# A change to a kernel

A Trainium2 kernel in raw Bass. Each change is traced through the code before it is run; then its result is given, and at the end why.

## The inputs

From the reference program:

~~~python
D_MODEL = 1024
BATCH = 1
SEQ = 512
DEPTH = 2
HEAD_DIM = 64
N_A_LAYERS = DEPTH // 2
N_B_LAYERS = DEPTH - N_A_LAYERS
FOX_HEADS = D_MODEL // HEAD_DIM
SWA_Q_HEADS = D_MODEL // HEAD_DIM
SWA_KV_HEADS = SWA_Q_HEADS // 8
SWA_GROUP = SWA_Q_HEADS // SWA_KV_HEADS
WINDOW = 128
Q_BLOCK = 128
D_FF = 4 * D_MODEL
N_BUCKETS = 32
REL_MAX_DIST = 128
NORM_EPS = 1e-6
kernel_name = "yoco_fox_swa_sink_hybrid"
_drawn_inputs = setup_inputs
def setup_inputs(seed: int = 0) -> dict:
    key = jax.random.key(seed)
    ks = jax.random.split(key, 20)
    f32 = jnp.float32
    hw = FOX_HEADS * HEAD_DIM
    qw = SWA_Q_HEADS * HEAD_DIM
    kvw = SWA_KV_HEADS * HEAD_DIM
    def nrm(k, shape, fan_in):
        return jax.random.normal(k, shape, f32) * (fan_in ** -0.5)
    def gain(k, shape):
        return 1.0 + 0.05 * jax.random.normal(k, shape, f32)
    return {
        "x": jax.random.normal(ks[0], (BATCH, SEQ, D_MODEL), f32),
        "g_attn": gain(ks[1], (DEPTH, D_MODEL)),
        "g_mlp": gain(ks[2], (DEPTH, D_MODEL)),
        "w_in_a": nrm(ks[3], (N_A_LAYERS, D_MODEL, 3 * hw + FOX_HEADS), D_MODEL),
        "b_f": 3.0 + 0.5 * jax.random.normal(ks[4], (N_A_LAYERS, FOX_HEADS), f32),
        "gq_a": gain(ks[5], (N_A_LAYERS, HEAD_DIM)),
        "gk_a": gain(ks[6], (N_A_LAYERS, HEAD_DIM)),
        "w_out_a": nrm(ks[7], (N_A_LAYERS, hw, D_MODEL), hw),
        "g_kv": gain(ks[8], (D_MODEL,)),
        "w_kv": nrm(ks[9], (D_MODEL, 2 * kvw), D_MODEL),
        "gk_b": gain(ks[10], (HEAD_DIM,)),
        "w_q_b": nrm(ks[11], (N_B_LAYERS, D_MODEL, qw), D_MODEL),
        "gq_b": gain(ks[12], (N_B_LAYERS, HEAD_DIM)),
        "sinks": 0.5 * jax.random.normal(ks[13], (N_B_LAYERS, SWA_Q_HEADS), f32),
        "rel_bias": 0.2 * jax.random.normal(ks[14], (N_BUCKETS, SWA_Q_HEADS), f32),
        "w_out_b": nrm(ks[15], (N_B_LAYERS, qw, D_MODEL), qw),
        "w_up": nrm(ks[16], (DEPTH, D_MODEL, D_FF), D_MODEL),
        "w_down": nrm(ks[17], (DEPTH, D_FF, D_MODEL), D_FF),
    }
def setup_inputs(seed=0):
    import zlib
    import numpy as np
    out = dict(_drawn_inputs(seed))
    spreads = {}
    factors = {'gq_a': 3.57,
     'gk_a': 3.5,
     'g_kv': 5.081,
     'gk_b': 8.0,
     'gq_b': 8.0,
     'sinks': 64.0,
     'rel_bias': 3.375}
    for name, (base, spread) in spreads.items():
        noise = np.random.default_rng([zlib.crc32(name.encode()), seed]).standard_normal(out[name].shape)
        drawn = base * np.exp(spread * noise) if base else spread * noise
        out[name] = __import__('jax').numpy.asarray(drawn.astype(out[name].dtype))
    for name, factor in factors.items():
        out[name] = (out[name] * factor).astype(out[name].dtype)
    return out
~~~

## The kernel

This version passes the check below. Parts that the changes do not touch are left out, as marked.

~~~python
from contextlib import ExitStack
import numpy as np
import concourse.bass as bass
from concourse import mybir
ALU = mybir.AluOpType
ACT = mybir.ActivationFunctionType
F32 = mybir.dt.float32
F32R = mybir.dt.float32r
AX_X = mybir.AxisListType.X
P = 128
D = 1024
T = 512
HD = 64
HEADS = 16
PAIRS = HEADS // 2
F = 4 * D
KC = D // P
TB = T // P
FH = F // 2 // P
WINDOW = 128
N_BUCKETS = 32
# ... lines 22 to 24 left out
UNIT = 2048
U_V = 0
U_PAIR = 4
# ... lines 28 to 33 left out
FILL_V, FILL_ATTN0, FILL_OUT_A, FILL_MLP0, FILL_KV, FILL_Q, FILL_OUT_B, FILL_MLP1 = range(8)
GAIN = {FILL_V: 0, FILL_ATTN0: 0, FILL_Q: 1, FILL_MLP0: 2, FILL_MLP1: 3, FILL_KV: 4}
C_IDENT, C_BLK, C_OND = 0, 128, 256
C_TEMP = 384
C_ANTI, C_ONES, C_MASKA, C_MASKT, C_HOT, C_NEG = 384, 512, 640, 768, 896, 1280
C_ALL = 1664
# ... lines 40 to 60 left out
def build(nc, x, g_attn, g_mlp, w_in_a, b_f, gq_a, gk_a, w_out_a, g_kv, w_kv, gk_b,
          w_q_b, gq_b, sinks, rel_bias, w_out_b, w_up, w_down, consts, out):
    with ExitStack() as ctx:
# ... lines 64 to 75 left out
        def sem(name):
            return ctx.enter_context(nc.semaphore(name))
        hT = sb("hT", [P, KC, T])
        xn_hi = sb("xn_hi", [P, KC, T], F32R)
        xn_lo = sb("xn_lo", [P, KC, T], F32R)
        stage = sb("stage", [P, 2, UNIT])
        w_hi = sb("w_hi", [P, 2, UNIT], F32R)
        w_lo = sb("w_lo", [P, 2, UNIT], F32R)
# ... lines 84 to 86 left out
        rst = sb("rst", [P, 2, T])
# ... lines 88 to 96 left out
        gains = sb("gains", [P, 44])
        half_gains = sb("half_gains", [P, 4])
        bf = sb("bf", [P, 1])
# ... lines 100 to 102 left out
        rel = sb("rel", [P, HEADS])
        v_rst = sb("v_rst", [P, TB])
        area = cursor[0]
        KB = 1024
# ... lines 107 to 114 left out
        x_in = at("x_in", [P, TB, D], F32, area)
        ctemp = at("ctemp", [P, C_ALL - C_TEMP], F32, area + 16 * KB)
        g_in = at("g_in", [16, P], F32, area + 25 * KB)
        g_in2 = at("g_in2", [28, P], F32, area + 26 * KB)
        ext_sb = at("ext_sb", [HEADS, 384], F32, area + 46 * KB)
        v_all = at("v_all", [P, PAIRS, TB, P], F32, area)
# ... lines 121 to 126 left out
        ct = at("ct", [P, 4, T], F32, area + 46 * KB)
        diag = at("diag", [P, 2, T], F32R, area + 46 * KB)
        raw = at("raw", [P, 2, T], F32, area + 70 * KB)
        fox_sq_hi = at("fox_sq_hi", [P, T], F32R, area + 66 * KB)
        fox_sq_lo = at("fox_sq_lo", [P, T], F32R, area + 68 * KB)
        wf = at("wf", [P, KC, P], F32, area + 54 * KB)
        wf_hi = at("wf_hi", [P, KC, P], F32R, area + 58 * KB)
        wf_lo = at("wf_lo", [P, KC, P], F32R, area + 62 * KB)
        hk_hi = at("hk_hi", [P, HEADS, 2 * WINDOW], F32R, area)
        hk_lo = at("hk_lo", [P, HEADS, 2 * WINDOW], F32R, area + 16 * KB)
        v_t = at("v_t", [P, T], F32, area + 44 * KB)
        q_rst = at("q_rst", [P, T], F32, area + 32 * KB)
        swa_sq_hi = at("swa_sq_hi", [P, T], F32R, area + 40 * KB)
        swa_sq_lo = at("swa_sq_lo", [P, T], F32R, area + 42 * KB)
        q_rec = at("q_rec", [P, T], F32, area + 38 * KB)
        q_raw = at("q_raw", [P, 2, T], F32, area + 34 * KB)
        swa_p = at("swa_p", [P, 2, 896], F32, area + 48 * KB)
        swa_vx = at("swa_vx", [P, 2, TB, 192], F32, area + 55 * KB)
        q_hl = at("q_hl", [P, 2, T], F32R, area + 61 * KB)
        kd_hi = at("kd_hi", [P, 2, T], F32R, area + 65 * KB)
        kd_lo = at("kd_lo", [P, 2, T], F32R, area + 69 * KB)
        swa_diag = at("swa_diag", [P, 2, T], F32R, area + 73 * KB)
        psink = [at("psink0", [P, T], F32, sq_off + 2 * KB), at("psink1", [P, T], F32, rst_off + 2 * KB)]
        ident = kept[:, C_IDENT:C_IDENT + P]
        blk = kept[:, C_BLK:C_BLK + P]
        ones_d = kept[:, C_OND:C_OND + P]
        ps = ctx.enter_context(nc.psum_tensor("ps", [P, 8, T], F32))
# ... lines 154 to 159 stand in the diff
        landed = [sem("landed0"), sem("landed1")]
        w_hi_ready = sem("w_hi_ready")
        w_lo_ready = sem("w_lo_ready")
        w_used = sem("w_used")
        constants_ready = sem("constants_ready")
        gains_turned = sem("gains_turned")
        bias_row_made = sem("bias_row_made")
        bias_row_ready = sem("bias_row_ready")
        bias_row_stored = sem("bias_row_stored")
        hank_landed = sem("hank_landed")
        x_turned = sem("x_turned")
        h_written = sem("h_written")
        norm_squared = sem("norm_squared")
        norm_accumulated = sem("norm_accumulated")
        norm_summed = sem("norm_summed")
        norm_refined = sem("norm_refined")
# ... lines 176 to 178 left out
        xn_hi_ready = sem("xn_hi_ready")
        xn_ready = sem("xn_ready")
        v_rstd_turned = sem("v_rstd_turned")
        v_rstd_ready = sem("v_rstd_ready")
        v_chunk_used = sem("v_chunk_used")
        v_stored = sem("v_stored")
# ... lines 185 to 188 left out
        gate_scalar_step = sem("gate_scalar_step")
# ... lines 190 to 240 left out
        swa_recip_step = sem("swa_recip_step")
        swa_recip_refined = sem("swa_recip_refined")
        swa_v_ready = sem("swa_v_ready")
        swa_out_stored = sem("swa_out_stored")
        u_ready = sem("u_ready")
        r_made = sem("r_made")
        r_hi_ready = sem("r_hi_ready")
        r_lo_ready = sem("r_lo_ready")
        fin_ready = sem("fin_ready")
        fin_turned = sem("fin_turned")
        out_copied = sem("out_copied")
        out_stored = [sem("out_stored0"), sem("out_stored1")]
        def after(eng, s, count):
# ... lines 254 to 260 stand in the diff
        def _(sp):
            def slot_free(u):
                after(sp, w_lo_ready, u - 1)
            def load(u, s, src, **shape):
                slot_free(u)
                dst = stage[:, s, :].rearrange("p (k n) -> p k n", **shape)
# ... lines 267 to 279 stand in the diff
                    sp.dma_start(g_in2[0:16, :], g_mlp.rearrange("l (k p) -> (l k) p", p=P)).then_inc(small_landed, 16)
                    sp.dma_start(g_in2[16:24, :], g_kv.rearrange("(k p) -> k p", p=P)).then_inc(small_landed, 16)
                    for n, g in enumerate((gq_a[0], gk_a[0], gq_b[0], gk_b)):
                        sp.dma_start(g_in2[24 + n:25 + n, :].rearrange("o (t d) -> o t d", t=2),
                                     g[None, None, :].to_broadcast([1, 2, HD])).then_inc(small_landed, 16)
                    sp.wait_ge(wf_zero, 2)
                    sp.dma_start(bf[0:HEADS, :], b_f[0].rearrange("(h o) -> h o", o=1)).then_inc(wf_landed, 16)
                    sp.dma_start(wf[:, :, 0:HEADS], w_in[:, :, 3 * D:3 * D + HEADS]).then_inc(wf_landed, 16)
            def load_pair(i, s):
                slot_free(U_PAIR + i)
                dst = stage[:, s, :].rearrange("p (t k n) -> p t k n", t=2, k=KC)
                for t in range(2):
                    sp.dma_start(dst[:, t], w_in[:, :, bass.ds(i * P + t * D, P)]).then_inc(landed[s], 16)
            with sp.Fori(0, PAIRS // 2) as i:
                for j in range(2):
                    load_pair(2 * i + j, (U_PAIR + j) % 2)
            def load_out(which, w):
                src = w.rearrange("(k p) n -> p k n", p=P)
                with sp.Fori(0, 2) as i:
                    for j in range(2):
                        u = U_OUT[which] + j
                        load(u + 2 * i, u % 2, src[:, :, bass.ds(i * 512 + 256 * j, 256)], k=KC)
            def load_mlp(d):
                layer, half = d // 2, d % 2
                up = w_up[layer].rearrange("(k p) n -> p k n", p=P)
                with sp.Fori(0, 4) as i:
# ... lines 306 to 315 left out
            sp.wait_ge(xn_ready, KC * (FILL_OUT_A + 1))
            sp.wait_ge(bias_row_stored, 16)
            hank_src = bass.AP(ext.tensor, 0, [[1, P], [384, HEADS], [1, 2 * WINDOW]])
            sp.dma_start(hank[:], hank_src).then_inc(hank_landed, 16)
            load_mlp(1)
            load(U_KV, U_KV % 2, w_kv.rearrange("(k p) n -> p k n", p=P), k=KC)
            wq = w_q_b[0].rearrange("(k p) n -> p k n", p=P)
            for v in range(4):
                load(U_Q + v, (U_Q + v) % 2, wq[:, :, 256 * v:256 * v + 256], k=KC)
# ... lines 325 to 327 left out
            dst = out[0].rearrange("(b p) n -> p b n", p=P)
            for n in range(KC):
                sp.wait_ge(out_copied, n + 1)
                sp.dma_start(dst[:, :, n * P:(n + 1) * P], out_sb[:, n % 2]).then_inc(out_stored[n % 2], 16)
            for s in range(2):
                sp.wait_ge(out_stored[s], 16 * KC // 2)
        @block.gpsimd
        def _(pool):
            nc.gpsimd.memset(wf[:], 0.0).then_inc(wf_zero, 1)
            def low(u, s):
                pool.wait_ge(w_hi_ready, u + 1)
                for q in range(4):
                    c = slice(q * UNIT // 4, (q + 1) * UNIT // 4)
                    ins = nc.gpsimd.tensor_tensor(w_lo[:, s, c], stage[:, s, c], w_hi[:, s, c].bitcast(F32),
                                                  ALU.subtract)
                ins.then_inc(w_lo_ready, 1)
            def low_squares(lo, hi, t, ready, count, split):
                pool.wait_ge(ready, count)
# ... lines 346 to 352 stand in the diff
                fox_squares(i, 0)
                low(U_PAIR + i + 1, s)
                fox_squares(i, 1)
            fox_step(1, 0)
            with pool.Fori(1, PAIRS // 2) as t:
                fox_step(2 * t, 1)
                fox_step(2 * t + 1, 0)
            low(U_PAIR + PAIRS + 1, 1)
            with pool.Fori((U_PAIR + PAIRS + 2) // 2, (U_Q + 1) // 2) as i:
                low(2 * i, 0)
                low(2 * i + 1, 1)
            low(U_Q + 1, (U_Q + 1) % 2)
            pool.wait_ge(hankel_hi_ready, 1)
            for half in range(2):
                heads = slice(half * HEADS // 2, (half + 1) * HEADS // 2)
                nc.gpsimd.tensor_tensor(hk_lo[:, heads, :], hank[:, heads, :], hk_hi[:, heads, :].bitcast(F32),
                                        ALU.subtract).then_inc(hankel_lo_ready, 1)
                if half == 0:
                    low(U_Q + 2, (U_Q + 2) % 2)
            for j in range(PAIRS - 2):
                low_squares(swa_sq_lo, swa_sq_hi, 0, swa_squared, j + 4, swa_squares_split)
                if j % 2 == 1:
                    u = U_Q + 3 + j // 2
                    low(u, u % 2)
            u = U_Q + PAIRS // 2 + 2
            low(u, u % 2)
            assert (u + 1) % 2 == 0
            with pool.Fori((u + 1) // 2, N_UNITS // 2) as i:
                low(2 * i, 0)
                low(2 * i + 1, 1)
            low(N_UNITS - 1, 0)
        @block.scalar
        def _(act):
            def split(count, u, s):
                act.wait_ge(landed[s], 16 * count)
                after(act, w_used, u - 1)
                nc.scalar.activation(w_hi[:, s, :], stage[:, s, :], ACT.Copy).then_inc(w_hi_ready, 1)
            act.preload_act_table_set("natural_log_exp_and_others")
            act.dma_start(g_in[:], g_attn.rearrange("l (k p) -> (l k) p", p=P)).then_inc(gain_landed, 16)
            def norm_square(q, h_base, c, slot):
                act.wait_ge(h_written, h_base + c + 1)
                after(act, norm_accumulated, 9 * q + c if not (q == 0 and isinstance(c, int) and c < 2) else 0)
                src = hT[:, bass.ds(c, 1), :].rearrange("p a n -> p (a n)")
                nc.scalar.activation(sqt[:, slot, :], src, ACT.Square).then_inc(norm_squared, 1)
            def norm_rstd(q):
                act.wait_ge(norm_summed, q + 1)
                nc.scalar.activation(rst[:, 0, :], ps[:, 7, :], ACT.Ln, bias=EPS).then_inc(norm_ln_step, 1)
                act.wait_ge(norm_ln_step, 2 * q + 1)
                nc.scalar.activation(rst[:, 0, :], rst[:, 0, :], ACT.Exp, scale=-0.5).then_inc(norm_ln_step, 1)
                act.wait_ge(norm_ln_step, 2 * q + 2)
                nc.scalar.activation(sqt[:, 0, :], rst[:, 0, :], ACT.Square).then_inc(norm_rstd_ready, 1)
# ... lines 404 to 411 stand in the diff
                                         scale=gains[:, c:c + 1]).then_inc(xn_hi_ready, 1)
            def h_hi(fill, h_base, c):
                act.wait_ge(h_written, h_base + c + 1)
                src = hT[:, bass.ds(c, 1), :].rearrange("p a n -> p (a n)")
# ... lines 416 to 436 stand in the diff
            act.dma_start(ext, ext_sb[:]).then_inc(bias_row_stored, 16)
            split(2 + 2, 4, 0)
            fill_hi()
# ... lines 440 to 446 stand in the diff
            nc.scalar.activation(ct[:, 1, :], ct[:, 1, :], ACT.Exp, scale=-1.0).then_inc(gate_scalar_step, 1)
            act.wait_ge(gate_scalar_step, 3)
            nc.scalar.activation(ct[:, 1, :], ct[:, 1, :], ACT.Ln, bias=1.0).then_inc(gate_scalar_step, 1)
            def fox_square(i, t):
                if t == 0:
                    act.wait_ge(fox_q_projected, i + 1)
                else:
                    act.wait_ge(w_used, U_PAIR + i + 1)
                after(act, fox_normed, 2 * i - 1 + t)
                nc.scalar.activation(raw[:, t, :], ps[:, t, :], ACT.Copy)
                ins = nc.scalar.activation(sqt[:, t, :], ps[:, t, :], ACT.Square)
                if not (isinstance(i, int) and i == 0):
                    after(act, fox_summed, 2 * i + t)
                    ins = nc.scalar.activation(fox_sq_hi[:], ps[:, t, :], ACT.Square)
                ins.then_inc(fox_squared, 1)
            def fox_rstd(i, t):
                act.wait_ge(fox_summed, 2 * i + t + 1)
                nc.scalar.activation(rst[:, t, :], ps[:, t, :], ACT.Ln, bias=EPS).then_inc(fox_ln_step, 1)
                act.wait_ge(fox_ln_step, 4 * i + 2 * t + 1)
                nc.scalar.activation(rst[:, t, :], rst[:, t, :], ACT.Exp, scale=-0.5).then_inc(fox_ln_step, 1)
                act.wait_ge(fox_ln_step, 4 * i + 2 * t + 2)
                nc.scalar.activation(sqt[:, t, :], rst[:, t, :], ACT.Square).then_inc(fox_rstd_ready, 1)
            def fox_hi(i):
                act.wait_ge(fox_normed, 2 * i + 2)
                for e in range(2):
                    after(act, fox_scores_done, 2 * i - 1 + e)
                    own = slice(64 * e, 64 * e + 64)
                    nc.scalar.activation(qk_hi[own, :, e, :], qkn[own], ACT.Copy).then_inc(fox_hi_ready, 1)
            def fox_cross(i):
                for e in range(2):
                    own, other = slice(64 * e, 64 * e + 64), slice(64 - 64 * e, 128 - 64 * e)
                    nc.scalar.activation(qk_x[own, 0, e, :], qkn[own, 0, :], ACT.Copy)
                    nc.scalar.activation(qk_x[other, 1, e, :], qkn[own, 1, :], ACT.Copy).then_inc(fox_cross_ready, 1)
# ... lines 480 to 490 left out
            def reciprocal(dst, den, done, n):
                nc.scalar.activation(dst, den, ACT.Ln).then_inc(done, 1)
                act.wait_ge(done, 2 * n + 1)
                nc.scalar.activation(dst, dst, ACT.Exp, scale=-1.0).then_inc(done, 1)
# ... lines 495 to 519 left out
            def out_hi(which, ready, c):
                act.wait_ge(ready, 2 * c + 2)
                nc.scalar.activation(o_hi[which][:, c, :], o_t[:, c, :], ACT.Copy).then_inc(xn_hi_ready, 1)
# ... lines 523 to 633 left out
            nc.scalar.activation(hk_hi[:], hank[:], ACT.Copy).then_inc(hankel_hi_ready, 1)
# ... lines 635 to 667 left out
            for n in range(KC):
# ... lines 669 to 671 left out
                if n >= 1:
# ... lines 673 to 675 left out
                    nc.scalar.activation(out_sb[:, turn_out % 2], ps[:, 6 + turn_out % 2, :].rearrange(
                        "p (b n) -> p b n", b=TB), ACT.Copy).then_inc(out_copied, 1)
            act.wait_ge(fin_turned, KC)
            act.wait_ge(out_stored[1], 16 * (KC // 2 - 1))
            nc.scalar.activation(out_sb[:, 1], ps[:, 7, :].rearrange("p (b n) -> p b n", b=TB),
                                 ACT.Copy).then_inc(out_copied, 1)
        @block.vector
        def _(dve):
            V = nc.vector
            nc.vector.memset(bf[:], 0.0).then_inc(wf_zero, 1)
# ... lines 686 to 691 left out
            def newton(square, mean_square, y, refined, count):
                V.scalar_tensor_tensor(out=square, in0=mean_square, scalar=EPS, in1=square, op0=ALU.add,
                                       op1=ALU.mult).then_inc(refined, 1)
                dve.wait_ge(refined, count - 1)
                V.scalar_tensor_tensor(out=y, in0=square, scalar=-3.0, in1=y, op0=ALU.add,
                                       op1=ALU.mult).then_inc(refined, 1)
# ... lines 698 to 701 left out
            dve.wait_ge(gains_turned, 1)
            V.tensor_copy(gains[:, 0:16], ps[:, 7, 0:16]).then_inc(constants_ready, 1)
            acc_zero()
            def x_hat_chunk(c):
                V.scalar_tensor_tensor(out=x_hat[:, c, :], in0=hT[:, c, :], scalar=-0.5, in1=rst[:, 0, :],
                                       op0=ALU.mult, op1=ALU.mult).then_inc(xhat_ready, 1)
            def h_lo(fill, c):
                dve.wait_ge(xn_hi_ready, KC * fill + c + 1)
                one = [t[:, bass.ds(c, 1), :].rearrange("p a n -> p (a n)") for t in (hT, xn_hi, xn_lo)]
                V.scalar_tensor_tensor(out=one[2], in0=one[0], scalar=gains[:, bass.ds(8 * GAIN[fill] + c, 1)],
                                       in1=one[1].bitcast(F32), op0=ALU.mult, op1=ALU.subtract).then_inc(xn_ready, 1)
            def out_lo(which, fill, c):
                dve.wait_ge(xn_hi_ready, KC * fill + c + 1)
                V.tensor_tensor(o_lo[which][:, c, :], o_t[:, c, :], o_hi[which][:, c, :].bitcast(F32),
                                ALU.subtract).then_inc(xn_ready, 1)
            for c in range(KC):
                dve.wait_ge(x_turned, c + 1)
                V.tensor_copy(hT[:, c, :], ps[:, c, :]).then_inc(h_written, 1)
                if c >= 1:
                    h_lo(FILL_V, c - 1)
            h_lo(FILL_V, KC - 1)
            for c in range(KC):
                norm_add(0, c, c % 2)
            dve.wait_ge(bias_row_made, 1)
            V.tensor_tensor(ext_sb[:], ps[0:HEADS, 6, 0:384], ctemp[0:HEADS, C_NEG - C_TEMP:C_NEG - C_TEMP + 384],
                            ALU.add).then_inc(bias_row_ready, 1)
# ... lines 728 to 735 stand in the diff
            V.tensor_scalar(nsink[:], sinkb[:], -1.0, None, ALU.mult).then_inc(constants_ready, 1)
            dve.wait_ge(wf_landed, 32)
            V.tensor_copy(wf_hi[:], wf[:]).then_inc(wf_split, 1)
            dve.wait_ge(wf_split, 1)
            V.tensor_tensor(wf_lo[:], wf[:], wf_hi[:].bitcast(F32), ALU.subtract).then_inc(wf_split, 1)
            dve.wait_ge(ctemp_landed, 16)
            for dst, src in ((ident_r, ident), (blk_r, blk), (anti_r, C_ANTI), (ones_r, C_ONES), (maskA_r, C_MASKA), (maskT_r, C_MASKT)):
                if isinstance(src, int):
                    src = ctemp[:, src - C_TEMP:src - C_TEMP + P]
# ... lines 745 to 768 stand in the diff
                ins = V.tensor_copy(qk_hi[rows, 0, e, :].rearrange("p (b n) -> p b n", b=TB),
                                    ctemp[rows, None, C_ONES - C_TEMP:C_ONES - C_TEMP + P].to_broadcast([64, TB, P]))
            ins.then_inc(ones_ready, 1)
            dve.wait_ge(bias_row_stored, 16)
            V.memset(ct[:, 3, :], 1.0).then_inc(gate_vector_step, 1)
            dve.wait_ge(gate_scalar_step, 4)
            V.scalar_tensor_tensor(out=ct[:, 1, :], in0=ct[:, 0, :], scalar=0.0, in1=ct[:, 1, :],
                                   op0=ALU.min, op1=ALU.subtract).then_inc(gate_vector_step, 1)
            dve.wait_ge(gate_vector_step, 2)
            V.tensor_tensor_scan(out=ct[:, 2, :], data0=ct[:, 3, :], data1=ct[:, 1, :], initial=0.0,
                                 op0=ALU.mult, op1=ALU.subtract).then_inc(gate_vector_step, 1)
            dve.wait_ge(gate_vector_step, 3)
            V.tensor_copy(c_split[0:32, :], ct[0:32, 2, :]).then_inc(gate_vector_step, 1)
            dve.wait_ge(gate_vector_step, 4)
            V.tensor_tensor(c_split[32:64, :], ct[0:32, 2, :], c_split[0:32, :].bitcast(F32),
                            ALU.subtract).then_inc(gate_vector_step, 1)
            dve.wait_ge(gate_vector_step, 5)
            def fox_c(i):
                for e in range(2):
                    after(dve, fox_scores_done, 2 * i - 1 + e)
                    V.tensor_scalar(qk_hi[64 - 64 * e:128 - 64 * e, 1, e, :], c_split[:].bitcast(F32),
                                    pick[:, bass.ds(2 * i + e, 1)], None, ALU.mult).then_inc(fox_c_ready, 1)
            def fox_vx(i):
                after(dve, fox_out_done, 2 * i)
                for e in range(2):
                    src = v_all[:, bass.ds(i, 1), :, HD * e:HD * e + HD].rearrange("p a b n -> p (a b) n")
                    ins = V.tensor_copy(vx[:, :, 2 * HD * e:2 * HD * e + HD], src)
                ins.then_inc(fox_v_ready, 1)
            def fox_norm(i, t):
# ... lines 798 to 800 left out
                V.scalar_tensor_tensor(out=qkn[:, t, :], in0=raw[:, t, :], scalar=half_gains[:, t:t + 1],
                                       in1=rst[:, t, :], op0=ALU.mult, op1=ALU.mult).then_inc(fox_normed, 1)
            def fox_lo(i):
                for e in range(2):
# ... lines 805 to 807 left out
                    V.tensor_tensor(qk_x[own, 1, e, :], qkn[own, 1, :], qk_hi[own, 1, e, :].bitcast(F32),
                                    ALU.subtract).then_inc(fox_lo_ready, 1)
            def fox_max(j):
                for e in range(2):
# ... lines 812 to 819 left out
                    V.tensor_tensor(diag[:, e, :].rearrange("p (b n) -> p b n", b=TB),
                                    ident[:, None, :].to_broadcast([P, TB, P]),
                                    nm[:, e, :, None].to_broadcast([P, TB, P]), ALU.mult).then_inc(fox_diag_ready, 1)
            def reciprocal(y, den, refined, n):
# ... lines 824 to 826 left out
                V.scalar_tensor_tensor(out=y, in0=den, scalar=2.0, in1=y, op0=ALU.add, op1=ALU.mult).then_inc(refined, 1)
                dve.wait_ge(refined, 2 * n + 2)
            def fox_out(j):
                dve.wait_ge(fox_recip_step, 2 * j + 2)
                reciprocal(ct[:, 2, :], ct[:, 3, :], fox_recip_refined, j)
                for e in range(2):
                    own = slice(64 * e, 64 * e + 64)
                    dst = o_t[own, bass.ds(j, 1), :].rearrange("p a n -> p (a n)")
                    V.tensor_tensor(dst, ps[own, 4 + 3 * e, :], ct[own, 2, :], ALU.mult).then_inc(fox_out_stored, 1)
# ... lines 836 to 862 left out
            def add_chunk(bank, c):
                dst = hT[:, bass.ds(c, 1), :].rearrange("p a n -> p (a n)")
                V.tensor_tensor(dst, dst, ps[:, bank, :], ALU.add).then_inc(h_written, 1)
            def add_out(which, q, fill):
                acc_zero()
                with dve.Fori(0, 2) as t:
                    for j in range(2):
                        dve.wait_ge(w_used, U_OUT[which] + 2 * t + j + 1)
# ... lines 871 to 876 left out
            def mlp_up(d):
                scale = rst[:, 0:1, :].to_broadcast([P, 2, T])
                with dve.Fori(0, 4) as t:
                    for j in range(2):
                        i = 2 * t + j
                        dve.wait_ge(w_used, U_UP[d] + i + 1)
                        V.scalar_tensor_tensor(out=qkn[:], in0=ps[:, 2 * j:2 * j + 2, :], scalar=0.0, in1=scale,
                                               op0=ALU.max, op1=ALU.mult).then_inc(u_ready, 1)
# ... lines 885 to 914 left out
            def swa_query_raw(i):
                if i % 2 == 0:
                    dve.wait_ge(swa_q_projected, i // 2 + 1)
                else:
                    dve.wait_ge(w_used, U_Q + i // 2 + 1)
                swa_raw(i + 1, Q_BANKS[i], q_raw[:, i % 2, :])
            def swa_norm(m, raw, dst, gain):
                dve.wait_ge(swa_rstd_ready, m + 1)
                newton(sqt[:, 0, :], ps[:, 1, :], q_rst[:], swa_rstd_refined, 2 * m + 2)
                V.scalar_tensor_tensor(out=dst, in0=raw, scalar=half_gains[:, gain:gain + 1], in1=q_rst[:],
                                       op0=ALU.mult, op1=ALU.mult).then_inc(swa_normed, 1)
# ... lines 926 to 932 left out
            dve.wait_ge(w_used, U_KV + 1)
# ... lines 934 to 936 left out
            V.tensor_tensor(v_t[:], ps[:, 2, :], rst[:, 0, :], ALU.mult).then_inc(v_t_ready, 1)
# ... lines 938 to 950 left out
            for g in range(2):
                src = ps[:, 7, :].rearrange("p (b n) -> p b n", b=TB)[:, :, HD * g:HD * g + HD]
# ... lines 953 to 955 left out
            def swa_max(j):
                for e in range(2):
# ... lines 958 to 969 left out
                    V.tensor_tensor(swa_diag[:, e, :].rearrange("p (b n) -> p b n", b=TB),
                                    ident[:, None, :].to_broadcast([P, TB, P]),
                                    nm[:, e, :, None].to_broadcast([P, TB, P]), ALU.mult).then_inc(swa_diag_ready, 1)
# ... lines 973 to 978 left out
            def swa_out(j):
                dve.wait_ge(swa_recip_step, 2 * j + 2)
                reciprocal(q_rec[:], qkn[:, 1, :], swa_recip_refined, j)
                for e in range(2):
                    own = slice(64 * e, 64 * e + 64)
                    V.tensor_tensor(o_t[own, j, :], ps[own, 6 + e, :], q_rec[own, :], ALU.mult).then_inc(swa_out_stored, 1)
# ... lines 985 to 1007 left out
            for n in range(KC):
                dve.wait_ge(w_used, U_DOWN[3] + n + 1)
# ... lines 1010 to 1012 left out
        def _(pe):
            mm = nc.tensor.matmul
            def three(out_, st_hi, st_lo, mv_hi, mv_lo, start, stop):
                mm(out_, st_hi, mv_hi, start=start, stop=False)
                mm(out_, st_hi, mv_lo, start=False, stop=False)
                return mm(out_, st_lo, mv_hi, start=False, stop=stop)
            pe.wait_ge(consts_landed, 16)
            pe.wait_ge(gain_landed, 16)
            nc.tensor.transpose(ps[:, 7, 0:16], g_in[:], ident[0:16, 0:16]).then_inc(gains_turned, 1)
            for b in range(TB):
                pe.wait_ge(x_landed[b], 16)
                for c in range(KC):
                    if b == 0 and c == KC - 1:
                        pe.wait_ge(constants_ready, 1)
                    ins = nc.tensor.transpose(ps[:, c, b * P:(b + 1) * P], x_in[:, b, c * P:(c + 1) * P], ident)
                    if b == TB - 1:
                        ins.then_inc(x_turned, 1)
# ... lines 1030 to 1077 stand in the diff
                after(pe, fox_rstd_refined, 4 * i - 3 + 2 * t)
                wh = w_hi[:, s, :].rearrange("p (t k n) -> p t k n", t=2, k=KC)
                wl = w_lo[:, s, :].rearrange("p (t k n) -> p t k n", t=2, k=KC)
                for k in range(KC):
                    if k == 4 and sum_before is not None:
                        fox_sum(*sum_before)
                    ins = three(ps[:, t, :], wh[:, t, k], wl[:, t, k], xn_hi[:, k, :], xn_lo[:, k, :], k == 0, k == KC - 1)
                ins.then_inc(w_used if t else fox_q_projected, 1)
            def fox_sum(i, t):
                if isinstance(i, int) and i == 0:
                    pe.wait_ge(fox_squared, t + 1)
                    mm(ps[:, t, :], blk, sqt[:, t, :], start=True, stop=True).then_inc(fox_summed, 1)
                else:
                    pe.wait_ge(fox_squares_split, 2 * i + t - 1)
                    mm(ps[:, t, :], blk_r[:], fox_sq_hi[:], start=True, stop=False)
                    mm(ps[:, t, :], blk_r[:], fox_sq_lo[:], start=False, stop=True).then_inc(fox_summed, 1)
            def fox_max_scores(j):
                def tile(e, qb, bank, c0, start=True):
                    n = (qb + 1) * P
                    mm(ps[:, bank, c0:c0 + n], qk_hi[:, 0, e, qb * P:(qb + 1) * P], qk_hi[:, 1, e, 0:n],
# ... lines 1098 to 1108 left out
                for e in range(2):
# ... lines 1110 to 1112 left out
                    mm(ps[:, b2, P:2 * P], ident_r[:], maskA_r[:], start=False, stop=True).then_inc(fox_max_scores_done, 1)
# ... lines 1114 to 1155 left out
            def unit_d(u, s, banks, fill=None, k_waits=False, m=(xn_hi, xn_lo)):
                pe.wait_ge(w_lo_ready, u + 1)
                wh = w_hi[:, s, :].rearrange("p (k n) -> p k n", k=KC)
                wl = w_lo[:, s, :].rearrange("p (k n) -> p k n", k=KC)
                for k in range(KC):
                    if k_waits:
                        pe.wait_ge(xn_ready, KC * fill + k + 1)
# ... lines 1163 to 1165 left out
                ins.then_inc(w_used, 1)
            def out_piece(which, j, halves, steps):
                u = U_OUT[which] + j
                fill = [FILL_OUT_A, FILL_OUT_B][which]
                wh = w_hi[:, u % 2, :].rearrange("p (k n) -> p k n", k=KC)
                wl = w_lo[:, u % 2, :].rearrange("p (k n) -> p k n", k=KC)
                for k in steps:
                    pe.wait_ge(w_lo_ready, u + 1)
                    pe.wait_ge(xn_ready, KC * fill + k + 1)
# ... lines 1175 to 1177 left out
                if steps[-1] == KC - 1:
                    ins.then_inc(w_used, 1)
            def proj_out_rest(which):
                h_base = [8, 32][which]
                u = U_OUT[which]
                for j in range(2, 4):
                    pe.wait_ge(h_written, h_base + 2 * (j - 1))
                    unit_d(u + j, (u + j) % 2, 2 * (j % 2), m=(o_hi[which], o_lo[which]))
            def mlp_up(d, fill, k_waits, q=None):
                u = U_UP[d]
                if q is not None:
                    pe.wait_ge(h_written, 14 if d == 0 else 38)
# ... lines 1190 to 1198 left out
            def down_unit(u, s, bank, d=None):
                pe.wait_ge(w_lo_ready, u + 1)
                wh = w_hi[:, s, :].rearrange("p (k n) -> p k n", k=FH)
                wl = w_lo[:, s, :].rearrange("p (k n) -> p k n", k=FH)
# ... lines 1203 to 1236 left out
            wh = w_hi[:, s, :].rearrange("p (k n) -> p k n", k=KC)
            wl = w_lo[:, s, :].rearrange("p (k n) -> p k n", k=KC)
# ... lines 1239 to 1246 left out
            def swa_proj(i, k_waits=False, sum_before=None, ks=range(KC)):
# ... lines 1248 to 1254 left out
                bank = Q_BANKS[i]
                wh = w_hi[:, s, :].rearrange("p (k n) -> p k n", k=KC)
                wl = w_lo[:, s, :].rearrange("p (k n) -> p k n", k=KC)
# ... lines 1258 to 1312 left out
            def swa_pv(j):
                g = j // (PAIRS // 2)
                after(pe, swa_out_stored, 2 * j)
                for qb in range(TB):
                    pe.wait_ge(swa_probs_ready, TB * j + qb + 1)
                    for e in range(2):
                        for kb in range(max(qb - 1, 0), qb + 1):
                            src = 256 * kb + P * (qb - kb)
# ... lines 1321 to 1393 left out
~~~

## The check

Each version is built for the chip and then run in the instruction-level simulator with its race detector on. The run must end, and the outputs must be finite and agree with the reference within bounds. A version can fail by a data race, a semaphore race, a deadlock, NaN or inf, wrong values, a read of memory that it has not written, or a refusal by the build. The simulator fills memory that was never written with NaN and refuses most reads of bytes that still belong to an earlier tile. The race detector takes semaphore waits and drains, with what follows from them, as order. Queue order serves between TensorE's matmuls and transposes, except in the row-tile case below; on another engine it does not order a compute instruction's write after an earlier compute instruction's read, whatever the distance. It also counts as data races, when nothing orders them, two engines on one PSUM bank and 32-partition quadrant, reads included; two matmuls from different row tiles of one tiling mode into one bank and quadrant; and two Pool instructions in which different Q7 cores both read or both write the same 16 partitions, the cores being counted from each operand's start partition. A wait on an engine's compute instruction covers its earlier compute instructions. Most reads of SBUF or PSUM bytes last written under another tensor's name are refused, padding included.

## Change 1, to the kernel above

~~~diff
--- before.py
+++ after.py
@@ -154,6 +154,8 @@
         ext = nc.dram_tensor("ext", [HEADS, 384], F32, kind="Internal").ap()
         x_landed = [sem(f"x_landed{b}") for b in range(TB)]
         consts_landed = sem("consts_landed")
+        v_quarter_landed = [sem(f"v_quarter_landed{k}") for k in range(KC // 2 - 1)]
+        v_quarter_hi = sem("v_quarter_hi")
         ctemp_landed = sem("ctemp_landed")
         gain_landed = sem("gain_landed")
         small_landed = sem("small_landed")
@@ -254,7 +256,8 @@
             if not (isinstance(count, int) and count <= 0):
                 eng.wait_ge(s, count)
         SCORE_BANKS = ((2, 3, 4), (5, 6, 7))
-        V_BANKS = (0, 2, 4, 0)
+        V_K = KC // 2
+        V_BANKS = ((0, 1, 2, 3), (4, 5, 6, 0))
         Q_BANKS = (0, 4, 0, 0, 0, 0, 0, 0)
         block = ctx.enter_context(nc.Block())
         @block.sync
@@ -267,13 +270,16 @@
                 sp.dma_start(dst, src).then_inc(landed[s], 16)
             sp.dma_start(kept[:], consts[:, 0:C_TEMP]).then_inc(consts_landed, 16)
             w_in = w_in_a[0].rearrange("(k p) n -> p k n", p=P)
-            for v in range(4):
+            quarter_landed = v_quarter_landed + [landed[0]]
+            for b in range(TB):
+                sp.dma_start(x_in[:, b, :], x[0, b * P:(b + 1) * P, :]).then_inc(x_landed[b], 16)
+            for k in range(V_K):
+                sp.dma_start(stage[:, 0, k * T:(k + 1) * T], w_in[:, k, 2 * D:2 * D + T]).then_inc(quarter_landed[k], 16)
+            for v in range(1, 4):
                 if v == 2:
                     sp.dma_start(ctemp[:], consts[:, C_TEMP:C_ALL]).then_inc(ctemp_landed, 16)
-                load(U_V + v, (U_V + v) % 2, w_in[:, :, 2 * D + 256 * v:2 * D + 256 * v + 256], k=KC)
-                if v == 0:
-                    for b in range(TB):
-                        sp.dma_start(x_in[:, b, :], x[0, b * P:(b + 1) * P, :]).then_inc(x_landed[b], 16)
+                ch, kh = v // 2, v % 2
+                load(U_V + v, (U_V + v) % 2, w_in[:, V_K * kh:V_K * kh + V_K, 2 * D + T * ch:2 * D + T * ch + T], k=V_K)
                 if v == 1:
                     sp.dma_start(rel[0:N_BUCKETS, :], rel_bias).then_inc(small_landed, 16)
                     sp.dma_start(sinkb[:], sinks[0].partition_broadcast(P)).then_inc(small_landed, 16)
@@ -346,7 +352,16 @@
                 nc.gpsimd.tensor_tensor(lo[:], sqt[:, t, :], hi[:].bitcast(F32), ALU.subtract).then_inc(split, 1)
             def fox_squares(i, t):
                 low_squares(fox_sq_lo, fox_sq_hi, t, fox_squared, 2 * i + t + 1, fox_squares_split)
-            with pool.Fori(0, U_PAIR // 2 + 1) as i:
+            for k in range(V_K):
+                if k < V_K - 1:
+                    pool.wait_ge(v_quarter_hi, k + 1)
+                else:
+                    pool.wait_ge(w_hi_ready, U_V + 1)
+                c = slice(k * T, (k + 1) * T)
+                ins = nc.gpsimd.tensor_tensor(w_lo[:, 0, c], stage[:, 0, c], w_hi[:, 0, c].bitcast(F32), ALU.subtract)
+            ins.then_inc(w_lo_ready, 1)
+            low(U_V + 1, 1)
+            with pool.Fori(1, U_PAIR // 2 + 1) as i:
                 low(2 * i, 0)
                 low(2 * i + 1, 1)
             def fox_step(i, s):
@@ -404,8 +419,10 @@
             def fill_hi():
                 for c in range(KC):
                     act.wait_ge(xhat_ready, c + 1)
-                    if c < KC - 1:
-                        act.wait_ge(v_chunk_used, c + 1)
+                    if c < V_K:
+                        act.wait_ge(w_used, U_V + 3)
+                    elif c < KC - 1:
+                        act.wait_ge(v_chunk_used, c - V_K + 1)
                     else:
                         act.wait_ge(w_used, U_V + 4)
                     nc.scalar.activation(xn_hi[:, c, :], x_hat[:, c, :], ACT.Identity,
@@ -416,21 +433,24 @@
                 dst = xn_hi[:, bass.ds(c, 1), :].rearrange("p a n -> p (a n)")
                 nc.scalar.activation(dst, src, ACT.Identity,
                                      scale=gains[:, bass.ds(8 * GAIN[fill] + c, 1)]).then_inc(xn_hi_ready, 1)
-            split(1, 0, 0)
+            def x_hi(c):
+                h_hi(FILL_V, 0, c)
             act.wait_ge(constants_ready, 1)
-            for c in range(KC):
-                h_hi(FILL_V, 0, c)
-                if 2 <= c < 6:
-                    if c == 2:
-                        act.wait_ge(landed[1], 16)
-                    quarter = slice((c - 2) * UNIT // 4, (c - 1) * UNIT // 4)
-                    ins = nc.scalar.activation(w_hi[:, 1, quarter], stage[:, 1, quarter], ACT.Copy)
-                    if c == 5:
-                        ins.then_inc(w_hi_ready, 1)
+            for k in range(V_K):
+                x_hi(k)
+                c = slice(k * T, (k + 1) * T)
+                if k < V_K - 1:
+                    act.wait_ge(v_quarter_landed[k], 16)
+                    nc.scalar.activation(w_hi[:, 0, c], stage[:, 0, c], ACT.Copy).then_inc(v_quarter_hi, 1)
+                else:
+                    act.wait_ge(landed[0], 16)
+                    nc.scalar.activation(w_hi[:, 0, c], stage[:, 0, c], ACT.Copy).then_inc(w_hi_ready, 1)
+            for c in range(V_K, KC):
+                x_hi(c)
+            split(1, 1, 1)
             for c in range(KC):
                 norm_square(0, 0, c, c % 2)
-                if c == 3:
-                    split(2, 2, 0)
+            split(2, 2, 0)
             norm_rstd(0)
             split(2, 3, 1)
             act.wait_ge(bias_row_ready, 1)
@@ -440,7 +460,7 @@
             split(2 + 2, 5, 1)
             act.wait_ge(gate_projected, 1)
             act.wait_ge(bias_row_stored, 16)
-            nc.scalar.activation(ct[:, 0, :], ps[:, 6, :], ACT.Identity, bias=bf[:, 0:1]).then_inc(gate_scalar_step, 1)
+            nc.scalar.activation(ct[:, 0, :], ps[:, 7, :], ACT.Identity, bias=bf[:, 0:1]).then_inc(gate_scalar_step, 1)
             act.wait_ge(gate_scalar_step, 1)
             nc.scalar.activation(ct[:, 1, :], ct[:, 0, :], ACT.Abs).then_inc(gate_scalar_step, 1)
             act.wait_ge(gate_scalar_step, 2)
@@ -728,8 +748,19 @@
             norm_refine(0)
             for c in range(KC):
                 x_hat_chunk(c)
+            dve.wait_ge(v_rstd_turned, 1)
             dve.wait_ge(gains_turned, 2)
-            V.tensor_copy(gains[:, 16:44], ps[:, 6, 0:28]).then_inc(constants_ready, 1)
+            V.tensor_scalar(v_rst[:], ps[:, 7, 0:TB], -0.5, None, ALU.mult).then_inc(v_rstd_ready, 1)
+            dve.wait_ge(v_rstd_ready, 1)
+            def v_out(ch, b):
+                dve.wait_ge(w_used, U_V + 2 * ch + 2)
+                dst = v_all[:, 4 * ch:4 * ch + 4, b, :]
+                src = ps[:, V_BANKS[ch][b], :].rearrange("p (a n) -> p a n", a=4)
+                V.tensor_scalar(dst, src, v_rst[:, b:b + 1], None, ALU.mult).then_inc(v_stored, 1)
+            for b in range(TB):
+                v_out(0, b)
+            dve.wait_ge(gains_turned, 2)
+            V.tensor_copy(gains[:, 16:44], ps[:, 7, 8:36]).then_inc(constants_ready, 1)
             dve.wait_ge(constants_ready, 2)
             for n, scale in enumerate((-0.5 * float(HD) ** -0.5, -0.5, 0.25 * float(HD) ** -0.5, 0.25)):
                 V.tensor_scalar(half_gains[:, n:n + 1], gains[:, 40 + n:41 + n], scale, None, ALU.mult)
@@ -745,24 +776,13 @@
                 V.tensor_copy(dst[:], src)
             V.tensor_tensor(pick[:], ident[0:64, 0:HEADS], ident[0:64, 32:32 + HEADS], ALU.add)
             V.memset(vx[:, :, HD:2 * HD], 1.0).then_inc(ones_ready, 1)
-            dve.wait_ge(v_rstd_turned, 1)
-            V.tensor_scalar(v_rst[:], ps[:, 7, 0:TB], -0.5, None, ALU.mult).then_inc(v_rstd_ready, 1)
-            dve.wait_ge(v_rstd_ready, 1)
-            def v_out(v):
-                dve.wait_ge(w_used, U_V + v + 1)
-                bank = V_BANKS[v]
-                for half in range(2):
-                    src = ps[:, bank:bank + 2, :].rearrange("p a (b n) -> p (a b) n", b=2)[:, :, half * P:(half + 1) * P]
-                    ins = V.tensor_tensor(v_all[:, 2 * v + half], src, v_rst[:, :, None].to_broadcast([P, TB, P]), ALU.mult)
-                ins.then_inc(v_stored, 1)
-            for v in range(3):
-                v_out(v)
             for c in range(KC):
                 dve.wait_ge(xn_hi_ready, KC * FILL_ATTN0 + c + 1)
                 V.scalar_tensor_tensor(out=xn_lo[:, c, :], in0=x_hat[:, c, :], scalar=gains[:, c:c + 1],
                                        in1=xn_hi[:, c, :].bitcast(F32), op0=ALU.mult, op1=ALU.subtract
                                        ).then_inc(xn_ready, 1)
-            v_out(3)
+            for b in (3, 0, 1, 2):
+                v_out(1, b)
             dve.wait_ge(xn_ready, KC * FILL_ATTN0 + KC)
             for e in range(2):
                 rows = slice(64 - 64 * e, 128 - 64 * e)
@@ -1030,48 +1050,78 @@
             def norm_sum(q):
                 pe.wait_ge(norm_accumulated, 9 * q + 9)
                 mm(ps[:, 7, :], ones_d, acc, start=True, stop=True).then_inc(norm_summed, 1)
-            pe.wait_ge(h_written, 2)
-            for v in range(4):
-                u = U_V + v
-                s = u % 2
-                pe.wait_ge(w_lo_ready, u + 1)
-                if v == 3:
+            def v_views(v):
+                s = (U_V + v) % 2
+                return [w[:, s, :].rearrange("p (k n) -> p k n", k=V_K) for w in (w_hi, w_lo)]
+            blocks = [slice(b * P, (b + 1) * P) for b in range(TB)]
+            wh, wl = v_views(0)
+            for b in range(TB):
+                pe.wait_ge(h_written, b + 1)
+                for k in range(V_K):
+                    if b == 0:
+                        pe.wait_ge(xn_hi_ready, k + 1)
+                        if k < V_K - 1:
+                            pe.wait_ge(v_quarter_hi, k + 1)
+                        else:
+                            pe.wait_ge(w_hi_ready, U_V + 1)
+                    mm(ps[:, V_BANKS[0][b], :], xn_hi[:, k, blocks[b]], wh[:, k, :], start=k == 0, stop=False)
+                for k in range(V_K):
+                    if b == 0:
+                        pe.wait_ge(xn_ready, k + 1)
+                    mm(ps[:, V_BANKS[0][b], :], xn_lo[:, k, blocks[b]], wh[:, k, :], start=False, stop=False)
+            pe.wait_ge(w_lo_ready, U_V + 1)
+            for b in range(TB):
+                for k in range(V_K):
+                    ins = mm(ps[:, V_BANKS[0][b], :], xn_hi[:, k, blocks[b]], wl[:, k, :], start=False, stop=False)
+            ins.then_inc(w_used, 1)
+            wh, wl = v_views(1)
+            pe.wait_ge(w_lo_ready, U_V + 2)
+            for b in range(TB):
+                if b == 2:
+                    pe.wait_ge(ctemp_landed, 16)
+                    pe.wait_ge(small_landed, 16 * 8)
+                    mm(ps[0:HEADS, 6, 0:384], rel[0:N_BUCKETS, :],
+                       ctemp[0:N_BUCKETS, C_HOT - C_TEMP:C_HOT - C_TEMP + 384], start=True, stop=True).then_inc(bias_row_made, 1)
+                if b == 3:
+                    norm_sum(0)
+                for k in range(V_K):
+                    if b == 0:
+                        pe.wait_ge(xn_ready, V_K + k + 1)
+                    ins = three(ps[:, V_BANKS[0][b], :], xn_hi[:, V_K + k, blocks[b]], xn_lo[:, V_K + k, blocks[b]],
+                                wh[:, k, :], wl[:, k, :], False, k == V_K - 1)
+            ins.then_inc(w_used, 1)
+            wh, wl = v_views(2)
+            pe.wait_ge(w_lo_ready, U_V + 3)
+            for b in range(TB):
+                if b == 1:
+                    pe.wait_ge(norm_refined, 2)
+                    for bb in range(TB):
+                        ins = mm(ps[:, 7, bb:bb + 1], rst[:, 0, blocks[bb]], ident[:, 0:1], start=True, stop=True)
+                    ins.then_inc(v_rstd_turned, 1)
+                    nc.tensor.transpose(ps[:, 7, 8:36], g_in2[:], ident[0:28, 0:28]).then_inc(gains_turned, 1)
+                if b == 2:
+                    pe.wait_ge(bias_row_ready, 1)
+                if b == 3:
                     pe.wait_ge(v_stored, 1)
-                wh = w_hi[:, s, :].rearrange("p (k n) -> p k n", k=KC)
-                wl = w_lo[:, s, :].rearrange("p (k n) -> p k n", k=KC)
-                for k in range(KC):
-                    if v == 0:
-                        pe.wait_ge(xn_ready, k + 1)
-                    if (v, k) == (1, 5):
-                        pe.wait_ge(ctemp_landed, 16)
-                        pe.wait_ge(small_landed, 16 * 8)
-                        mm(ps[0:HEADS, 6, 0:384], rel[0:N_BUCKETS, :],
-                           ctemp[0:N_BUCKETS, C_HOT - C_TEMP:C_HOT - C_TEMP + 384], start=True, stop=True).then_inc(bias_row_made, 1)
-                    if (v, k) == (1, 6):
-                        norm_sum(0)
-                    if (v, k) == (2, 3):
-                        pe.wait_ge(norm_refined, 2)
-                        for b in range(TB):
-                            ins = mm(ps[:, 7, b:b + 1], rst[:, 0, b * P:(b + 1) * P], ident[:, 0:1], start=True, stop=True)
-                        ins.then_inc(v_rstd_turned, 1)
-                        pe.wait_ge(bias_row_ready, 1)
-                        nc.tensor.transpose(ps[:, 6, 0:28], g_in2[:], ident[0:28, 0:28]).then_inc(gains_turned, 1)
-                    for b in range(TB):
-                        o = ps[:, V_BANKS[v] + b // 2, 256 * (b % 2):256 * (b % 2) + 256]
-                        xs = slice(b * P, (b + 1) * P)
-                        ins = three(o, xn_hi[:, k, xs], xn_lo[:, k, xs], wh[:, k, :], wl[:, k, :],
-                                    k == 0 and b % 2 == 0, k == KC - 1 and b % 2 == 1)
-                    if v == 3 and k < KC - 1:
-                        ins.then_inc(v_chunk_used, 1)
-                ins.then_inc(w_used, 1)
+                for k in range(V_K):
+                    ins = three(ps[:, V_BANKS[1][b], :], xn_hi[:, k, blocks[b]], xn_lo[:, k, blocks[b]],
+                                wh[:, k, :], wl[:, k, :], k == 0, False)
+            ins.then_inc(w_used, 1)
+            wh, wl = v_views(3)
+            pe.wait_ge(w_lo_ready, U_V + 4)
+            for k in range(V_K):
+                for b in range(TB):
+                    ins = three(ps[:, V_BANKS[1][b], :], xn_hi[:, V_K + k, blocks[b]], xn_lo[:, V_K + k, blocks[b]],
+                                wh[:, k, :], wl[:, k, :], False, k == V_K - 1)
+                ins.then_inc(v_chunk_used if k < V_K - 1 else w_used, 1)
             pe.wait_ge(wf_split, 2)
             pe.wait_ge(constants_ready, 3)
             for k in range(KC):
                 pe.wait_ge(xn_ready, KC * FILL_ATTN0 + k + 1)
-                ins = three(ps[:, 6, :], wf_hi[:, k, :], wf_lo[:, k, :], xn_hi[:, k, :], xn_lo[:, k, :],
+                ins = three(ps[:, 7, :], wf_hi[:, k, :], wf_lo[:, k, :], xn_hi[:, k, :], xn_lo[:, k, :],
                             k == 0, k == KC - 1)
             ins.then_inc(gate_projected, 1)
-            pe.wait_ge(v_stored, 4)
+            pe.wait_ge(v_stored, 2 * TB)
             def proj_pair(i, s, t, sum_before=None):
                 if t == 0:
                     pe.wait_ge(w_lo_ready, U_PAIR + i + 1)
~~~

### Trace

1. Hunks in order.
 - Semaphores: three `v_quarter_landed`, one `v_quarter_hi`.
 - `V_K` = 4; `V_BANKS` becomes ((0,1,2,3),(4,5,6,0)).
 - SP: x blocks first, then unit 0 as four quarter DMAs into stage slot 0, then units 1 to 3 as (512-column half ch, k half kh).
 - Pool: unit 0 subtracts by quarters, `low(U_V + 1, 1)`, loop now 1..2.
 - ScalarE: `fill_hi` waits; x_hi interleaved with quarters; splits moved; gate read from bank 7.
 - VectorE: `v_rst` and `v_out(0, b)` moved earlier; gains copied from `ps[:, 7, 8:36]`; `v_out(1, b)` after the xn_lo fill.
 - TensorE: V projection rewritten, g_in2 transposed into bank 7, gate in bank 7, `v_stored` threshold 8.

2. Shapes and weights. Quarter k writes `stage[:, 0, 512k:512k+512]` from `w_in[:, k, 2D:2D+512]`. Units 1 to 3 use k=4, so 4 × 512 = 2048 = UNIT. `v_views` views the slots identically. Unit v means ch = v//2, kh = v%2: TensorE unit 1 uses `xn_hi[:, V_K + k]`, unit 2 uses k, unit 3 uses V_K + k. The pairing agrees.

3. Do the `landed` counts still hold? Quarter 3 goes to `landed[0]` (16), unit 2 makes 32, and pair 4 brings two DMAs, 64. `split(2, 2, 0)` waits 32 and `split(2 + 2, 4, 0)` waits 64. `landed[1]`: unit 1 gives 16, unit 3 gives 32. Could a later DMA meet an earlier wait? Unit 2 is loaded only at w_lo_ready ≥ 1, which follows ScalarE's wait of 16. Unit 3 needs w_lo_ready ≥ 2, after `split(1, 1, 1)`. Pair 4 needs 3, after the wait of 32. Each increment is ordered behind the wait below it.

4. Pool and ScalarE on unit 0. ScalarE copies quarters 0 to 2, each with `v_quarter_hi` +1, and quarter 3 with `w_hi_ready` +1. Pool waits k+1 for k<3 and w_hi_ready 1 for k=3, then increments w_lo_ready once. That wait covers the engine's earlier quarters. All operands start at partition 0, so each Q7 core keeps to its own partitions. Then low(1), and i=1,2 give units 2 to 5: six in all, as the old loop 0..2 gave.

5. Are w_hi and w_lo slots overwritten too early? `split(2, 2, 0)` waits w_used ≥ 1, `split(2, 3, 1)` waits 2, `split(4, 4, 0)` waits 3, `split(4, 5, 1)` waits 4. TensorE increments w_used once per unit, the fourth on unit 3's last k. Pool's w_lo writes follow through w_hi_ready. Slot reuse is ordered.

6. Unit 0 on TensorE. Before bank b it waits `h_written, b + 1`; VectorE has then copied transposed chunks 0..b out of banks 0..b. For b=0, each k waits xn_hi_ready k+1 and the matching quarter; the xn_lo loop waits xn_ready k+1. For b=1..3 the same chunks are already waited for. The wl pass waits w_lo_ready 1. Products are hi·hi, lo·hi, hi·lo, the same three as `three`. start is true only at k=0; unit 1 continues with False, and stops at k=3. A Trainium skill page (PSUM) gives a first matmul's clear as one bank by quadrants; the bias matmul and `norm_sum` between go to banks 6 and 7, so the open groups in 0 to 3 keep their bits.

7. Unit 1. b=0 waits xn_ready 5..8, so all eight VectorE copies are complete before banks 6 and 7 are written. The bias matmul at b=2 waits ctemp and 8 × 16 of small DMAs: rel, sinkb, g_mlp, g_kv and four gains, all issued after unit 1's load without a wait. At b=3 norm_sum needs norm_accumulated 9. Does this loop? ScalarE issues eight norm_squares after `split(1, 1, 1)`; VectorE adds them before it waits for bias_row_made. `split(2, 2, 0)` needs only unit 0. There is no cycle.

8. Unit 2, banks 4, 5, 6, 0. At b=1 TensorE waits norm_refined 2. That comes from VectorE after the bias read and after ScalarE's `norm_rstd(0)`, which waits for norm_summed; both precede unit 2 needs. Neither VectorE nor ScalarE waits on w_used 3 before that point. Four one-column matmuls write `ps[:, 7, 0:4]`, then the transpose writes `ps[:, 7, 8:36]`, 28 columns.

9. Bank 7 conflict: does VectorE read columns 0:4 while the transpose still writes that bank? The diff has both `dve.wait_ge(v_rstd_turned, 1)` and `dve.wait_ge(gains_turned, 2)` before the `v_rst` read. The second closes it. The two TensorE writes differ in depth (K=128, then K=28), but both begin at row 0 and are a full-array tile and a 32-row tile, not different row tiles of one mode; queue order serves.

10. Bank 6 at b=2: `bias_row_ready` guards VectorE's read of it. Bank 0 at b=3: `v_stored ≥ 1` is v_out(0,0), which reads bank 0. VectorE reaches it once b=1's turns are done and w_used ≥ 2, so b=3 cannot block it. Banks 1 to 3 are read while TensorE writes 4, 5, 6 and 0: disjoint.

11. v_out layout. dst `v_all[:, 4ch:4ch+4, b, :]` is [P,4,128], src is 512 columns as (a n); column 512ch + 128a is pair 4ch+a, as formerly 2v+half. The scalar `v_rst[:, b:b+1]` is one value per token, and tokens are the partitions. One PSUM tensor input, F32. `v_rstd_ready` is waited before use. v_all overlays x_in; w_used ≥ 2 covers all the transposes that read x_in.

12. fill_hi overwriting xn_hi. Chunks 0..3 are last read in unit 2: w_used 3. Chunk 4 waits v_chunk_used 1, 5 waits 2, 6 waits 3, 7 waits w_used 4. Unit 3 increments v_chunk_used after all four b for k=0..2. VectorE's xn_lo overwrite follows through xn_hi_ready 9+c. x_hat was written before v_rstd_turned is waited on, so ScalarE gets it.

13. Gate in bank 7. TensorE waits constants_ready 3, after the gains copy (2) out of bank 7. Is the gate read by ScalarE before scores write bank 7? fox_c uses c_split, behind gate_scalar_step 4. The full wait lines of the score tiles are left out; their `qk_hi[:, 1]` operand rests on that chain.

14. Ends. v_stored totals 4+4 = 8 = `2 * TB`; it precedes the pair projections into banks 0 and 1. v_all's later VectorE reads come after waits on gate_vector_step, whose increments come after the v_out instructions, so those are covered. Half_gains still follows constants_ready 2. Four extra semaphores are small against the 256 on the core, of which some are reserved.

15. Weighing: no fault is found. The riskiest new access is VectorE's read of bank 7 beside the g_in2 transpose, closed by `dve.wait_ge(gains_turned, 2)` placed ahead of it; next is bank 0's reuse, closed by `pe.wait_ge(v_stored, 1)`. The forecast is that the version passes, with residual doubt in unseen score waits.

Verdict before the run: it passes the check (chance of passing: 84 in 100).

### Result

The version passed the check.

## Why change 1 passed

A near version failed with a data race:

~~~text
PsumBankConflict: PSUM bank conflict (core 0): DVE READ(ps) and the earlier PE WRITE(ps) both use PSUM bank 7, partitions 0-31, and nothing orders them: the earlier instruction is PE instruction #148 and engine DVE is only synchronized with PE instructions through #147.
Prior Instruction I-3993 :  PE Matmult out=[dt.float32@ps_set+3592:[[4096, 128], [1, 28]]] in=[dt.float32@kept_58_set:[[384, 28], [1, 28]], dt.float32@g_in2_86_set:[[128, 28], [1, 128]]] start_tensor_calc=True stop_tensor_calc=True is_transpose=True tile_size=(32, 128) tile_position=(0, 0)  update:S[gains_turned]++1
[cut]
~~~

From that version to this one:

~~~diff
--- before.py
+++ after.py
@@ -750,4 +750,5 @@
                 x_hat_chunk(c)
             dve.wait_ge(v_rstd_turned, 1)
+            dve.wait_ge(gains_turned, 2)
             V.tensor_scalar(v_rst[:], ps[:, 7, 0:TB], -0.5, None, ALU.mult).then_inc(v_rstd_ready, 1)
             dve.wait_ge(v_rstd_ready, 1)
~~~

The tightest place is PSUM bank 7 in unit 2. TensorE writes the four rstd columns with `mm(ps[:, 7, bb:bb + 1], ...)`, increments `v_rstd_turned`, and at once transposes `g_in2` into `ps[:, 7, 8:36]`, incrementing `gains_turned`. VectorE then reads `ps[:, 7, 0:TB]` for `v_rst`. The columns are disjoint, but the rule goes by bank and 32-partition quadrant: the PSUM page of the Trainium skill says a TensorE write and a VectorE access to one bank and quadrant collide even at different addresses, and the check counts it too.

In this version `dve.wait_ge(gains_turned, 2)` stands before that read; the first count comes from the `g_in` transpose and the second from the `g_in2` transpose, so VectorE starts only after the transpose has completed. The near version lacked only that line. Its message names a DVE read and PE instruction #148, the `[1, 28]` transpose with `gains_turned` ++1, on bank 7, with DVE synchronized only through #147, which is likely the last rstd matmul, whose count is the one VectorE had waited for. The DVE instruction itself is not printed; the one-line diff makes the `v_rst` read the likely one. The later `gains_turned` wait stands after it and could not help.

The trace in hindsight. Step 9 decided it: it asked about this very read and transpose and closed the question with the added wait. The near run supports that step: without the line the pair is reported. The pass also settles, for this checker, step 9's claim that the 128-row and 32-row writes to bank 7 need no more than queue order, and step 13's doubt about the score tiles' use of bank 7, which rested on left-out lines. Neither is settled for the chip (not run).

To carry over. When a change moves a matmul or transpose into a PSUM bank that another engine is about to read, check that the reader waits for the last write into that bank and quadrant, not only for the write of the columns it reads, or that the moved write waits for the read.
